# A change to a kernel

A Trainium2 kernel in raw Bass. Each change is traced through the code before it is run; then its result is given, and at the end why.

## The inputs

From the reference program:

~~~python
D_MODEL = 1024
BATCH = 1
SEQ = 1024
DEPTH = 1
DEC_BATCH = 8
DEC_SEQ = 1
PAST_LEN = 8192
PAGE_SIZE = 128
POOL_WIDTH = D_MODEL // 2
POOL_WINDOWS = (2, 4, 8, 16)
N_POOL_GROUPS = len(POOL_WINDOWS)
POOL_GROUP_DIM = POOL_WIDTH // N_POOL_GROUPS
POOL_STATE_LEN = max(POOL_WINDOWS) - 1
N_HEADS = 8
QK_NOPE_DIM = 64
QK_ROPE_DIM = 32
QK_HEAD_DIM = QK_NOPE_DIM + QK_ROPE_DIM
V_HEAD_DIM = 64
MLA_WIDTH = N_HEADS * V_HEAD_DIM
Q_LORA_RANK = 384
KV_LORA_RANK = 256
MIX_WIDTH = POOL_WIDTH + MLA_WIDTH
IN_WIDTH = POOL_WIDTH + Q_LORA_RANK + KV_LORA_RANK + QK_ROPE_DIM
D_FF = 2816
CONV_WIDTH = 3
CONV_STATE_LEN = CONV_WIDTH - 1
ROPE_BASE = 10000.0
RMS_EPS = 1e-6
Q_BLOCK = 128
kernel_name = "hymba_pool_mla_convffn_step"
~~~

The reference program's inputs, by name, type and shape:

~~~text
x_prompt: float32 [1, 1024, 1024]
x_sample: float32 [8, 1, 1024]
cache_ckv: float32 [1, 640, 128, 256]
cache_kpe: float32 [1, 640, 128, 32]
state_pool: float32 [1, 8, 15, 512]
state_conv: float32 [1, 8, 2, 2816]
page_table: int32 [8, 64]
g_mix: float32 [1, 1024]
w_in: float32 [1, 1024, 1184]
g_q_a: float32 [1, 384]
w_uq: float32 [1, 384, 768]
g_qn: float32 [1, 80]
g_kv_a: float32 [1, 256]
w_uk: float32 [1, 256, 8, 64]
g_kn: float32 [1, 80]
w_uv: float32 [1, 256, 8, 64]
w_pool: float32 [1, 4, 128, 128]
s_pool: float32 [1, 512]
g_out: float32 [1, 1024]
w_o: float32 [1, 1024, 1024]
g_ffn: float32 [1, 1024]
w_gate: float32 [1, 1024, 2816]
w_up: float32 [1, 1024, 2816]
conv_w: float32 [1, 3, 2816]
conv_b: float32 [1, 2816]
w_down: float32 [1, 2816, 1024]
~~~

## The kernel

This version passes the check below. Parts that the changes do not touch are left out, as marked.

~~~python
from contextlib import ExitStack
import numpy as np
import concourse.bass as bass
from concourse import mybir
F32 = mybir.dt.float32
F32R = mybir.dt.float32r
I32 = mybir.dt.int32
ALU = mybir.AluOpType
ACT = mybir.ActivationFunctionType
AX = mybir.AxisListType
P = 128
D = 1024
DC = D // P
SEQ = 1024
# ... lines 15 to 17 left out
TOK = SEQ + NB
NT = SEQ // P + 1
PT = NT - 1
# ... lines 21 to 23 left out
NH, DN, DR, DV = 8, 64, 32, 64
# ... lines 25 to 30 left out
FF = 2816
FC = FF // P
# ... lines 33 to 58 left out
    def sem(self, name):
        return SEMAPHORES.alloc(self.nc, f"{self.tag}_{name}")
POST = [(0, 1, 0) for _ in range(NT)]
class Steps:
    def __init__(self, eng, sem, base=None):
        self.eng, self.sem, self.n, self.base = eng, sem, 0, base
# ... lines 65 to 74 left out
def newton_rsqrt(dve, step, out, mean, guess, tmp):
    step(dve.tensor_tensor(tmp, guess, guess, ALU.mult))
    step(dve.tensor_tensor(tmp, tmp, mean, ALU.mult))
    step(dve.tensor_scalar(tmp, tmp, -0.5, 1.5, ALU.mult, ALU.add))
    return dve.tensor_tensor(out, tmp, guess, ALU.mult)
def project_in(nc, io, keep):
# ... lines 81 to 83 left out
    with ExitStack() as stack:
# ... lines 85 to 137 left out
        def _(sp):
# ... lines 139 to 163 left out
            for n, i in enumerate(ORDER):
                if n >= 2 and n + 2 < NT:
                    load_x(n + 2)
                rows = P if i < PT else NB
# ... lines 168 to 170 left out
                sp.dma_start(dst("ckv", RK), ckv_nat[0:rows, n % 2, :]).then_inc(stored_kv[n % 2], 16)
# ... lines 172 to 180 left out
                sp.dma_start(dst("kpe", DR), keep.kpe[0:rows, i, :]).then_inc(stored_pe, 16)
# ... lines 182 to 188 left out
        def _(act):
# ... lines 190 to 219 left out
            def kept(n):
                i = ORDER[n]
                cols = slice(i * P, (i + 1) * P)
# ... lines 223 to 232 left out
                nc.scalar.activation(keep.cqT[:, :, cols], tr[:, bq, 0:RQ].rearrange("p (g t) -> p g t", t=P),
                                     ACT.Copy).then_inc(q_kept, 1)
                act.wait_ge(kv_turned, n + 1)
                nc.scalar.activation(keep.ckvT[:, :, cols], tr[:, bk, 0:RK].rearrange("p (g t) -> p g t", t=P),
# ... lines 237 to 333 left out
        def _(dve):
# ... lines 335 to 338 left out
            def norm_x(n):
                at = slice(n, n + 1)
                dve.wait_ge(gx_done, n + 1)
                step(nc.vector.tensor_scalar(tx[:, at], ssx[:, at], 1.0 / D, EPS, ALU.mult, ALU.add))
# ... lines 343 to 353 left out
            def latents(n):
                b = n % 2
                dve.wait_ge(u_out, n + 1)
                step(nc.vector.tensor_scalar(tl[:, n, 0:1], ssl[:, n, 0:1], 1.0 / RQ, EPS, ALU.mult, ALU.add))
                step(nc.vector.tensor_scalar(tl[:, n, 1:2], ssl[:, n, 1:2], 1.0 / RK, EPS, ALU.mult, ALU.add))
# ... lines 359 to 398 left out
        def _(pool):
# ... lines 400 to 408 left out
            def rotate(n):
# ... lines 410 to 418 left out
                nc.gpsimd.tensor_tensor(keep.kpe[:, i, HR:DR], rot[:, 2, :], rot[:, 3, :], ALU.add).then_inc(roped, 1)
# ... lines 420 to 434 left out
def make_heads(nc, io, keep):
    with ExitStack() as stack:
# ... lines 437 to 464 left out
        T = c.ps("T", [P, 2, 512])
# ... lines 466 to 494 left out
        def _(pe):
            def project(i):
                cols = slice(i * P, (i + 1) * P)
# ... lines 498 to 500 left out
                for k in range(2):
                    nc.tensor.matmul(K[:, i % 2, :], keep.ckvT[:, k, cols], w_uk[:, k, :],
# ... lines 503 to 505 left out
                for k in range(RQ // P):
                    for g in range(2):
                        last = nc.tensor.matmul(Q[:, i % 2, g, 0:4 * DH], keep.cqT[:, k, cols],
                                                w_uq[:, k, g * 4 * DH:(g + 1) * 4 * DH], start=(k == 0), stop=(k == 2))
                last.then_inc(projected, 1)
            def bank(n):
                if n >= 2:
                    pe.wait_ge(unit_out, n - 1)
                return T[:, n % 2, :]
            def turn(i):
                cols = slice(i * P, (i + 1) * P)
                for u in range(5):
# ... lines 518 to 520 left out
                    if u == 0:
                        for k in range(2):
                            last = nc.tensor.matmul(t[:, :], keep.ckvT[:, k, cols], w_uv[:, k, :],
# ... lines 524 to 558 left out
        def _(act):
# ... lines 560 to 581 left out
            def keep_units(i, us):
                for u in us:
# ... lines 584 to 587 left out
                    t = T[:, n % 2, :]
                    heads = t[0:DH, :].rearrange("p (h t) -> p h t", t=P)
                    hs = slice(4 * ((u - 1) % 2), 4 * ((u - 1) % 2) + 4)
                    cols = slice(i * P, (i + 1) * P) if i < PT else slice(SEQ, TOK)
# ... lines 592 to 594 left out
                    elif u < 3:
                        nc.scalar.activation(keep.kT[:, hs, cols], heads[:, :, 0:m], ACT.Copy).then_inc(unit_out, 1)
                    else:
                        if i == 0 and u == 3:
                            act.wait_ge(gains, 1)
                        dst = keep.qT[:, hs, cols] if i < PT else keep.q_new[:, hs, :]
# ... lines 601 to 609 left out
            def keep_pooled(g, j):
# ... lines 611 to 614 left out
                nc.scalar.activation(keep.mixT[:, g, j * F3:(j + 1) * F3], T[:, n % 2, 0:F3], ACT.Copy,
# ... lines 616 to 623 left out
        def _(dve):
            step = Steps(dve, dve_step)
            dve.wait_ge(consts, 16 * NCONST)
            nc.vector.tensor_scalar(keep.index[:], keep.pages[:], float(PAGE // 8), keep.sub_row[:], ALU.mult, ALU.add)
# ... lines 628 to 632 left out
            def sums(i):
                dve.wait_ge(squared, i + 1)
                step(nc.vector.tensor_reduce(ss[:, 0, :], sq_q[:].rearrange("p (h d) -> p h d", d=DH), AX.X, ALU.add))
                step(nc.vector.tensor_reduce(ss[:, 1, :], sq_k[:].rearrange("p (h d) -> p h d", d=DN), AX.X, ALU.add))
                step(nc.vector.tensor_scalar(ss[:, 1, :], ss[:, 1, :], kpe_ss[:, i:i + 1], None, ALU.add))
                nc.vector.tensor_scalar(mean[:], ss[:].rearrange("p a h -> p (a h)"), 1.0 / DH, EPS,
                                        ALU.mult, ALU.add).then_inc(summed, 1)
# ... lines 640 to 657 left out
            def sample_windows():
                dve.wait_ge(state_kept, 1)
                for g, w in enumerate(WINDOWS):
                    last = nc.vector.tensor_reduce(s_sum[:, g, :], keep.usT[:, g, :, HIST + 1 - w:HIST + 1], AX.X, ALU.add)
# ... lines 662 to 679 left out
            step(nc.vector.tensor_reduce(keep.s_own[:], prod, AX.X, ALU.add))
        @block.gpsimd
        def _(pool):
            step = Steps(pool, pool_step)
            pool.wait_ge(consts, 16 * NCONST)
            def rotate(i):
# ... lines 686 to 694 left out
                nc.gpsimd.tensor_tensor(b_, rot[:, 2], rot[:, 3], ALU.add).then_inc(rotated, 1)
                pool.wait_ge(rotated, i + 1)
            def window(g):
                src = keep.uT[:, g, :]
                for j in range(g + 1):
                    w, dst = 1 << j, run[:, j % 2, :]
                    done = 2 * w - 1
                    step(nc.gpsimd.tensor_tensor(dst[:, done:], src[:, done:], src[:, done - w:HIST + SEQ - w], ALU.add))
# ... lines 703 to 713 left out
def attend_prompt(nc, io, keep):
    with ExitStack() as stack:
# ... lines 716 to 723 left out
        T = c.ps("T", [P, 2, 512])
# ... lines 725 to 745 left out
        def _(pe):
# ... lines 747 to 756 left out
            def turn(n):
                for u in range(first_unit[n], first_unit[n + 1]):
# ... lines 759 to 762 left out
                    for j in range(m):
                        last = nc.tensor.transpose(T[:, u % 2, j * P:(j + 1) * P],
# ... lines 765 to 787 left out
        def _(dve):
            dve.wait_ge(mask_in, 16)
            def peak(n):
# ... lines 791 to 793 left out
                nc.vector.tensor_tensor(diag, diag, causal[:], ALU.add).then_inc(masked, 1)
# ... lines 795 to 814 left out
        def keep_unit(u):
            n, a, m = units[u]
            return (pT[:, (n // 2) % 2, n % 2, a * P:(a + m) * P], T[:, u % 2, 0:m * P])
# ... lines 818 to 855 left out
def gather(nc, io, keep, par, b):
    for n in range(CHUNKS):
        s = par * CHUNKS + n
        at = bass.IndirectOffsetOnAxis(ap=keep.index[:, b * CHUNKS + n:b * CHUNKS + n + 1], axis=0)
        for dst, name in ((keep.kpe_slots, "cache_kpe"), (keep.lat, "cache_ckv")):
            rows = io[name][0].rearrange("n (s k) c -> (n s) (k c)", k=8)
            nc.gpsimd.indirect_dma_start(dst[:, s, :], None, rows, at).then_inc(keep.slot_in[s], 16)
def attend_cache(nc, io, keep):
    with ExitStack() as stack:
# ... lines 865 to 922 left out
        def sequences(eng, body, last=None):
# ... lines 924 to 926 left out
        def _(pool):
            def tail(b):
# ... lines 929 to 931 left out
                for n, (a, z) in enumerate(PARTS if b == NB - 1 else ((0, TILES),)):
                    pool.wait_ge(summed, b * TILES + z)
                    pool.wait_ge(pe_summed, b * CHUNKS + z // 8)
                    step(nc.gpsimd.tensor_tensor(mean[:, a:z], ss[:, par, a:z], kss[:, par, a:z].unsqueeze(2)
                                                 .to_broadcast([P, z - a, NH]), ALU.add))
                    nc.gpsimd.tensor_scalar(mean[:, a:z], mean[:, a:z], 1.0 / DH, EPS, ALU.mult, ALU.add)\
# ... lines 938 to 940 left out
                    step(nc.gpsimd.tensor_tensor(raw[:, par, a:z], raw[:, par, a:z], rot[:, par, a:z], ALU.add))
# ... lines 942 to 1129 left out
        def _(dve):
# ... lines 1131 to 1160 left out
            def sums(par, b, n, tiles=(0, 1)):
                for t in tiles:
                    dve.wait_ge(squared, b * TILES + 2 * n + t + 1)
                    nc.vector.tensor_reduce(ss[:, par, 2 * n + t, :], sq[:, t].rearrange("p a (h d) -> p (a h) d", d=DN),
                                            AX.X, ALU.add).then_inc(summed, 1)
                    nc.vector.tensor_copy(raw[:, par, 2 * n + t, :].rearrange("p (a h) -> p a h", a=2),
                                          KK[:, t, :, SCORES[par]]).then_inc(scored, 1)
            def rotary_scores(par, b, n):
# ... lines 1169 to 1173 left out
                nc.vector.tensor_reduce(kss[:, par, 8 * n:8 * n + 8], kpe_sq[:], AX.X, ALU.add)\
                  .then_inc(pe_summed, 1)
            def tail(par, b, n):
# ... lines 1177 to 1189 left out
                elif n == 17:
                    dve.wait_ge(probs_done, b + 1)
                    nc.vector.tensor_reduce(keep.total[:, bass.ds(b, 1), :].rearrange("p o h -> p (o h)"),
                                            probs[:].rearrange("p t h -> p h t"), AX.X, ALU.add)\
# ... lines 1194 to 1207 left out
            nc.vector.tensor_tensor(keep.s_new[0:NB], mine, off, ALU.add)
# ... lines 1209 to 1216 left out
            for s in range(4):
                rows = slice(DR * s, DR * (s + 1))
                last = nc.vector.tensor_copy(keep.q_pe[rows, :, s, :], B[rows].rearrange("p h b -> p b h"))
# ... lines 1220 to 1230 left out
def merge(nc, io, keep):
    with ExitStack() as stack:
# ... lines 1233 to 1260 left out
        OUT = c.ps("OUT", [P, 2, 2, 512])
        SS = c.ps("SS", [P, 2, P])
        T = c.ps("T", [P, 2, 512])
        F = T[:, 0, 0:P].rearrange("p (b c h) -> p b c h", b=NB, c=2)
        L, OT, O = SS[:, 0, 0:NB * NH], OUT[:, 1, 1, 0:4 * NB], T[0:NB, 1, :]
# ... lines 1266 to 1285 left out
        def _(sp):
            def load(i):
# ... lines 1288 to 1296 left out
                else:
                    sp.wait_ge(pad_set, 2)
                    sp.wait_ge(head_stored, 16)
                    with nc.allow_non_contiguous_dma(reason="eight columns of decode tokens"):
# ... lines 1301 to 1311 left out
            with nc.allow_non_contiguous_dma(reason="eight columns of decode tokens"):
# ... lines 1313 to 1324 left out
        def _(pool):
            step = Steps(pool, pool_step)
            for i in range(NT):
                pool.wait_ge(squared, i + 1)
                step(nc.gpsimd.tensor_tensor(sq[:, :, 0:2, :], sq[:, :, 0:2, :], sq[:, :, 2:4, :], ALU.add))
                nc.gpsimd.tensor_tensor(sq[:, :, 0, :], sq[:, :, 0, :], sq[:, :, 1, :], ALU.add).then_inc(chunks_added, 1)
        @block.tensor
        def _(pe):
# ... lines 1333 to 1339 left out
            def turn(i):
                pe.wait_ge(normed, i + 1)
                for u in range(2):
                    if i >= 1:
                        pe.wait_ge(lo_done, 2 * i - 1 + u)
                    for j in range(4):
                        k = 4 * u + j
                        last = nc.tensor.transpose(T[:, u, j * P:(j + 1) * P], h2[:, k * P:(k + 1) * P], keep.ident[:])
# ... lines 1348 to 1368 left out
            for i in range(NT):
                b = i % 2
                pe.wait_ge(m_lo_done, i + 1)
                for a in range(2):
                    if i >= 1:
                        pe.wait_ge(x1_half, 2 * i - 1 + a)
                    for k in range(4 * a, 4 * a + 4):
                        if i == 0:
                            pe.wait_ge(w_lo_done, k + 1)
                        for n, (h, w) in enumerate(((m_hi, w_hi), (m_hi, w_lo), (m_lo, w_hi))):
                            for g in range(2):
                                last = nc.tensor.matmul(OUT[:, a, g, :], h[:, b, k, :], w[:, k, g * 512:(g + 1) * 512],
# ... lines 1381 to 1388 left out
        def _(act):
# ... lines 1390 to 1410 left out
            def hi(i):
                n = P if i < PT else NB
                for u in range(2):
                    act.wait_ge(turned, 2 * i + u + 1)
                    nc.scalar.activation(keep.h_hi[:, 4 * u:4 * u + 4, i * P:i * P + n],
                                         T[:, u, :].rearrange("p (c t) -> p c t", t=P)[:, :, 0:n],
# ... lines 1417 to 1431 left out
        def _(dve):
            step = Steps(dve, dve_step)
            def split(i):
# ... lines 1435 to 1438 left out
                nc.vector.tensor_scalar(mean[:, 0:2], SS[:, :, 0], 1.0 / PW, EPS, ALU.mult, ALU.add).then_inc(averaged, 1)
# ... lines 1440 to 1445 left out
            def add(i, halves):
                b = i % 2
                dve.wait_ge(x_in[b], 16 * (i // 2 + 1))
                for a in halves:
# ... lines 1450 to 1454 left out
                    nc.vector.scalar_tensor_tensor(out=x1[:, b, :], in0=OUT[:, a].rearrange("p g n -> p (g n)"),
                                                   scalar=r_mix[:, b, a:a + 1], in1=x[:, b, :] if a == 0 else x1[:, b, :],
                                                   op0=ALU.mult, op1=ALU.add).then_inc(x1_half, 1)
# ... lines 1458 to 1460 left out
            def norm_x1(i):
                n = P if i < PT else NB
                dve.wait_ge(x_guessed, i + 1)
                step(nc.vector.tensor_scalar(mean[:, 2:3], ssx[:, i:i + 1], 1.0 / D, EPS, ALU.mult, ALU.add))
# ... lines 1465 to 1467 left out
                for u in range(2):
                    dve.wait_ge(hi_done, 2 * i + u + 1)
                    nc.vector.tensor_tensor(keep.h_lo[:, 4 * u:4 * u + 4, i * P:i * P + n],
                                            T[:, u, :].rearrange("p (c t) -> p c t", t=P)[:, :, 0:n],
# ... lines 1472 to 1476 left out
            step(nc.vector.tensor_reduce(total[:], own[:].rearrange("p b h -> p h b"), AX.X, ALU.add))
# ... lines 1478 to 1494 left out
            for i in range(NT):
                add(i, (0,))
                if i + 1 < NT:
                    split(i + 1)
                add(i, (1,))
                norm_x1(i)
def gate_and_up(nc, io, keep):
    with ExitStack() as stack:
# ... lines 1503 to 1508 left out
        taps = c.sb("taps", [P, FC, 20])
        newc = keep.newc
        rows = keep.gT[0:20, FC - 3:FC, :].rearrange("p c t -> p (c t)")[:, 0:FF]
        GU = c.ps("GU", [P, 6, 512])
        T = c.ps("T", [P, FC, 20])
# ... lines 1514 to 1522 left out
        def chunks(eng, body):
            body(0, True, False)
            with eng.Fori(1, FC - 1) as f:
                body(f, False, False)
            body(FC - 1, False, True)
        @block.sync
        def _(sp):
# ... lines 1530 to 1533 left out
            sp.dma_start(rows[0:16, :], io["state_conv"][0].rearrange("b r c -> (b r) c")).then_inc(rows_in, 16)
            sp.dma_start(rows[16:19, :], io["conv_w"][0]).then_inc(rows_in, 16)
            sp.dma_start(rows[19:20, :], io["conv_b"]).then_inc(rows_in, 16)
# ... lines 1537 to 1539 left out
            with sp.Fori(1, FC) as f:
# ... lines 1541 to 1544 left out
        def _(pe):
            def chunk(f, first, last):
                for kind in range(2):
# ... lines 1548 to 1557 left out
                    if first and kind == 0:
                        pe.wait_ge(rows_in, 48)
                        for n in range(FC):
                            ins = nc.tensor.transpose(T[:, n, :], rows[:, n * P:(n + 1) * P], keep.ident[0:20, 0:20])
                        ins.then_inc(turned, 1)
            chunks(pe, chunk)
        @block.scalar
        def _(act):
            def hi(kind, n_in):
                act.wait_ge(raw_in[kind], n_in)
                nc.scalar.activation(w_hi[:, kind], raw[kind], ACT.Copy).then_inc(hi_done[kind], 1)
            hi(0, 16)
            hi(1, 16)
            act.wait_ge(padded, 1)
            def chunk(f, first, last):
                act.wait_ge(ready[0], f + 1)
                if not first:
                    act.wait_ge(convolved, f)
                nc.scalar.activation(gate[:, 2:2 + TOK].rearrange("p (j t) -> p j t", j=3), GU[:, 0:3, 0:F3], ACT.Copy)\
                  .then_inc(gate_copied, 1)
                if not last:
                    hi(0, f * 16 + 32)
                act.wait_ge(convolved, f + 1)
                nc.scalar.activation(sig, acc, ACT.Exp, scale=-1.0).then_inc(exped, 1)
                if not last:
                    act.wait_ge(ready[1], f + 1)
                    hi(1, f * 16 + 32)
            chunks(act, chunk)
        @block.vector
        def _(dve):
            LINKS = 5
            nc.vector.memset(gate[:, 0:2], 0.0).then_inc(padded, 1)
            def lo(kind, f):
                dve.wait_ge(hi_done[kind], f + 1)
                nc.vector.tensor_tensor(w_lo[:, kind], raw[kind], w_hi[:, kind].bitcast(F32),
                                        ALU.subtract).then_inc(lo_done[kind], 1)
            lo(0, 0)
            lo(1, 0)
            dve.wait_ge(turned, 1)
            nc.vector.tensor_copy(taps[:], T[:]).then_inc(kept, 1)
            dve.wait_ge(kept, 1)
            def chunk(f, first, last):
                done = [0]
                def link(ins):
                    ins.then_inc(dve_step, 1)
                    done[0] += 1
                    dve.wait_ge(dve_step, f * LINKS + done[0])
                at = lambda a, z: taps[:, bass.ds(f, 1), a:z].rearrange("p o n -> p (o n)")
                state = taps[:, bass.ds(f, 1), 0:2 * NB].rearrange("p o (b r) -> p (o b) r", r=2)
                if not first:
                    dve.wait_ge(multiplied, f)
                dve.wait_ge(gate_copied, f + 1)
                link(nc.vector.tensor_scalar(acc, gate[:, 2:2 + TOK], at(18, 19), at(19, 20), ALU.mult, ALU.add))
                nc.vector.tensor_scalar(newc[:, bass.ds(f, 1), :].rearrange("p o n -> p (o n)"),
                                        gate[:, SEQ:SEQ + 2 + NB], 1.0, None, ALU.mult)
                for k in (1, 0):
                    nc.vector.scalar_tensor_tensor(out=acc[:, 0:SEQ], in0=gate[:, k:k + SEQ], scalar=at(16 + k, 17 + k),
                                                   in1=acc[:, 0:SEQ], op0=ALU.mult, op1=ALU.add)
                    ins = nc.vector.scalar_tensor_tensor(out=acc[:, SEQ:TOK], in0=state[:, :, k],
                                                         scalar=at(16 + k, 17 + k), in1=acc[:, SEQ:TOK],
                                                         op0=ALU.mult, op1=ALU.add)
                    if k == 1:
                        link(ins)
                    else:
                        ins.then_inc(convolved, 1)
                if not last:
                    lo(0, f + 1)
                dve.wait_ge(convolved, f + 1)
                dve.wait_ge(exped, f + 1)
                link(nc.vector.tensor_scalar(sig, sig, 1.0, None, ALU.add))
                link(nc.vector.reciprocal(sig, sig))
                link(nc.vector.tensor_tensor(acc, acc, sig, ALU.mult))
                dve.wait_ge(ready[1], f + 1)
                nc.vector.tensor_tensor(keep.gT[:, bass.ds(f, 1), :].rearrange("p o (j t) -> p (o j) t", j=3),
                                        acc.rearrange("p (j t) -> p j t", j=3), GU[:, 3:6, 0:F3], ALU.mult)\
                  .then_inc(multiplied, 1)
                if not last:
                    lo(1, f + 1)
            chunks(dve, chunk)
def down(nc, io, keep):
    with ExitStack() as stack:
        c = Ctx(nc, stack, "dn")
# ... lines 1640 to 1647 stand in the diff
        raw = [keep.down_raw[:, 0, :], keep.down_raw[:, 1, :]] + [more[:, n, :] for n in range(RING - 2)]
        w_hi = c.sb("w_hi", [P, 2, D], F32R)
        w_lo = c.sb("w_lo", [P, 2, D], F32R)
        g_hi = c.sb("g_hi", [P, 2, TILE3 * P], F32R)
        g_lo = c.sb("g_lo", [P, 2, TILE3 * P], F32R)
        y = c.sb("y", [P, TILE3, D])
        y_s = c.sb("y_s", [P, QD])
        OUT = c.ps("OUT", [P, TILE3, 2, 512])
        T = c.ps("T", [P, 2, 512])
        w_in = [*keep.down_in, *(c.sem(f"w_in{n}") for n in range(2, RING))]
        x_in = [c.sem(f"x_in{n}") for n in range(TILE3)]
        stored = [c.sem(f"stored{n}") for n in range(TILE3)]
        x_s_in, y_s_set, y_s_stored = c.sem("x_s_in"), c.sem("y_s_set"), c.sem("y_s_stored")
# ... lines 1661 to 1670 stand in the diff
        def uses(t):
            return sum(a + t < z for a, z in RUNS)
        def quarter(n):
            return slice(32 * n, 32 * n + NB), slice(n * QD, (n + 1) * QD)
        @block.sync
        def _(sp):
            for m, (q, f) in enumerate(CHUNKS_ALL):
                if m < 2:
# ... lines 1679 to 1685 stand in the diff
        def _(pool):
            def load_x(q):
                if q == 0:
                    pool.wait_ge(new_kept, len(NEW))
                    pool.dma_start(io["new_conv_prompt"][0, 0], new_rows[0:2, :]).then_inc(new_stored, 16)
                    pool.dma_start(io["new_conv_sample"][0, :, 1, :], new_rows[2:2 + NB, :]).then_inc(new_stored, 16)
                    pool.wait_ge(new_stored, 32)
                a, z = RUNS[q]
                for t in range(z - a):
                    if q >= 1:
                        pool.wait_ge(stored[t], 16 * q)
                    pool.dma_start(y[:, t, :], keep.x_dram[a + t]).then_inc(x_in[t], 16)
                if q == DECODE:
                    pool.wait_ge(y_s_set, 1)
                    for n in range(QUARTERS):
                        rows, cols = quarter(n)
                        pool.dma_start(y_s[rows, :], keep.x_dram[PT, 0:NB, cols]).then_inc(x_s_in, 16)
            def store(q):
                a, z = RUNS[q]
                for t in range(z - a):
                    i = a + t
                    pool.wait_ge(added, i + 1)
                    pool.dma_start(io["y_prompt"][0, i * P:(i + 1) * P, :], y[:, t, :]).then_inc(stored[t], 16)
            for q in range(PASSES):
# ... lines 1710 to 1719 stand in the diff
            pool.wait_ge(y_s_stored, 16 * QUARTERS)
        @block.tensor
        def _(pe):
            def turn_new(u):
                a, z = NEW[u]
                if u >= 2:
                    pe.wait_ge(new_kept, u - 1)
                for f in range(a, z):
                    last = nc.tensor.transpose(T[0:2 + NB, u % 2, (f - a) * P:(f - a + 1) * P], keep.newc[:, f, :],
                                               keep.ident[:])
                last.then_inc(new_turned, 1)
# ... lines 1731 to 1737 stand in the diff
                                            start=(f == 0), stop=(f == FC - 1))
                last.then_inc(used_s, 1)
            for m, (q, f) in enumerate(CHUNKS_ALL):
                a, z = RUNS[q]
                b = m % 2
# ... lines 1743 to 1750 stand in the diff
                        pe.wait_ge(added, (q - 1) * TILE3 + t + 1)
                    for k, (g, w) in enumerate(((g_hi, w_hi), (g_hi, w_lo), (g_lo, w_hi))):
                        for h in range(2):
# ... lines 1754 to 1759 stand in the diff
            def keep_new(us):
                for u in us:
                    a, z = NEW[u]
                    act.wait_ge(new_turned, u + 1)
                    nc.scalar.activation(new_rows[:, a * P:z * P], T[0:2 + NB, u % 2, 0:(z - a) * P], ACT.Copy)\
                      .then_inc(new_kept, 1)
            for m, (q, f) in enumerate(CHUNKS_ALL):
                a, z = RUNS[q]
                b = m % 2
                landed(act, m)
                if m >= 2:
                    act.wait_ge(used, m - 1)
                nc.scalar.activation(w_hi[:, b, :], raw[m % RING], ACT.Copy).then_inc(w_hi_done, 1)
                if m == 0:
                    keep_new((0, 1))
                nc.scalar.activation(g_hi[:, b, 0:(z - a) * P], keep.gT[:, f, a * P:z * P], ACT.Copy).then_inc(g_hi_done, 1)
                if m < 2:
                    keep_new(((2, 3), (4, 5))[m])
        @block.vector
        def _(dve):
# ... lines 1780 to 1786 stand in the diff
            nc.vector.memset(y_s[:], 0.0).then_inc(y_s_set, 1)
# ... lines 1788 to 1804 stand in the diff
def program(nc, io):
    with ExitStack() as stack:
        c = Ctx(nc, stack, "keep")
        keep = Keep()
        SEMAPHORES.taken = []
        keep.mixed_dram = nc.dram_tensor("mixed_scratch", (P, MIX // P, TOK), F32, kind="Internal").ap()
        keep.x_dram = nc.dram_tensor("x_scratch", (NT, P, D), F32, kind="Internal").ap()
        keep.ident = c.sb("ident", [P, P])
        keep.ones = c.sb("ones", [P, P])
        keep.sub_row = c.sb("sub_row", [P, 1])
        keep.fold = c.sb("fold", [P, NH])
        keep.own = c.sb("own", [NB, NB, NH])
        keep.g_out = c.sb("g_out", [P, DC])
        keep.total = c.sb("total", [P, NB, NH])
        keep.ctx = c.sb("ctx", [P, NB, RK])
        keep.q_s = keep.ctx[0:NB].rearrange("p b c -> p (b c)")[:, NH * DH:2 * NH * DH].rearrange("p (h d) -> p h d", h=NH)
        keep.w_uv = c.sb("w_uv", [P, RK // P, NH * DV])
        keep.gate_raw = keep.w_uv[:].rearrange("p c (a n) -> p (c a) n", n=P)
        keep.down_raw = keep.ctx[:].rearrange("p (t a) c -> p t (a c)", t=2)
        with ExitStack() as attention:
            c = Ctx(nc, attention, "attn")
            keep.w_uk = c.sb("w_uk", [P, RK // P, NH * DN])
            keep.s_own = c.sb("s_own", [NB, NH])
            keep.pages = c.sb("pages", [P, PAST // CHUNK * NB], I32)
            keep.index = c.sb("index", [P, PAST // CHUNK * NB], I32)
            keep.q_new = c.sb("q_new", [DH, NH, NB])
            keep.s_new = c.sb("s_new", [P, NB, NH])
            keep.q_pe = c.sb("q_pe", [P, NB, 4, NH])
            keep.qa_hi = c.sb("qa_hi", [P, 2, NB, NH], F32R)
            keep.qa_lo = c.sb("qa_lo", [P, 2, NB, NH], F32R)
            keep.ckv_s = c.sb("ckv_s", [P, RK])
            with ExitStack() as late:
                c = Ctx(nc, late, "late")
                keep.cos = c.sb("cos", [P, NT, HR])
                keep.sin = c.sb("sin", [P, NT, HR])
                keep.kpe = c.sb("kpe", [P, NT, DR])
                keep.room = c.sb("room", [P, NH * TOK])
                keep.qT = keep.room[0:DH, :].rearrange("p (h t) -> p h t", h=NH)
                with ExitStack() as mid:
                    c = Ctx(nc, mid, "mid")
                    keep.uT = c.sb("uT", [P, len(WINDOWS), HIST + SEQ])
                    keep.usT = c.sb("usT", [P, len(WINDOWS), NB, HIST + 1])
                    keep.cqT = c.sb("cqT", [P, RQ // P, NT * P])
                    keep.ckvT = c.sb("ckvT", [P, RK // P, NT * P])
                    project_in(nc, io, keep)
                    keep.kT = c.sb("kT", [DH, NH, SEQ])
                    keep.v = c.sb("v", [P, PT, NH * DV])
                    keep.mixT = c.sb("mixT", [P, MIX // P, TOK])
                    make_heads(nc, io, keep)
                    attend_prompt(nc, io, keep)
            SEMAPHORES.recycle(nc)
            with ExitStack() as decode:
                c = Ctx(nc, decode, "dec")
                keep.lat = c.sb("lat", [P, 2 * CHUNKS, 8 * RK])
                keep.kpe_slots = c.sb("kpe_slots", [P, 2 * CHUNKS, 8 * DR])
                keep.slot_in = [c.sem(f"slot_in{n}") for n in range(2 * CHUNKS)]
                attend_cache(nc, io, keep)
        SEMAPHORES.recycle(nc)
        with ExitStack() as mlp:
            c = Ctx(nc, mlp, "mlp")
            keep.newc = c.sb("newc", [P, FC, 2 + NB])
            keep.gate_in = c.sem("gate_in")
            keep.down_in = [c.sem(f"down_in{n}") for n in range(2)]
            with ExitStack() as hidden:
                far = Ctx(nc, hidden, "mlp")
                keep.h_hi = far.sb("h_hi", [P, DC, TOK], F32R, side="right")
                keep.h_lo = far.sb("h_lo", [P, DC, TOK], F32R, side="right")
                merge(nc, io, keep)
                keep.gT = c.sb("gT", [P, FC, TOK])
                gate_and_up(nc, io, keep)
            down(nc, io, keep)
_OUTS = [
    ("y_prompt", (1, SEQ, D)), ("y_sample", (NB, 1, D)),
    ("new_ckv_prompt", (1, 1, SEQ, RK)), ("new_kpe_prompt", (1, 1, SEQ, DR)),
    ("new_pool_prompt", (1, 1, HIST, PW)), ("new_conv_prompt", (1, 1, 2, FF)),
    ("new_ckv_sample", (1, NB, 1, RK)), ("new_kpe_sample", (1, NB, 1, DR)),
    ("new_pool_sample", (1, NB, HIST, PW)), ("new_conv_sample", (1, NB, 2, FF)),
]
def constants():
    pos = np.zeros((NT, P), np.float32)
# ... lines 1885 to 1906 left out
    arrays, io = {}, {}
# ... lines 1908 to 1910 left out
        io[name] = nc.dram_tensor(f"in_{name}", a.shape, mybir.dt.from_np(a.dtype), kind="ExternalInput").ap()
    for name, shape in _OUTS:
        io[name] = nc.dram_tensor(f"out_{name}", shape, F32, kind="ExternalOutput").ap()
# ... lines 1914 to 1916 left out
~~~

## The check

Each version is built for the chip and then run in the instruction-level simulator with its race detector on. The run must end, and the outputs must be finite and agree with the reference within bounds. A version can fail by a data race, a semaphore race, a deadlock, NaN or inf, wrong values, a read of memory that it has not written, or a refusal by the build. The simulator fills memory that was never written with NaN and refuses most reads of bytes that still belong to an earlier tile.

## Change 1, to the kernel above

~~~diff
--- before.py
+++ after.py
@@ -1640,8 +1640,9 @@
         TILE3 = 3
         RUNS = ((0, 3), (3, 6), (6, 8))
         PASSES = len(RUNS)
-        DECODE = PASSES - 1
+        DECODE = 1
         QUARTERS, QD = 4, D // 4
+        GROUP = 2
         RING = 6
         CHUNKS_ALL = [(q, f) for q in range(PASSES) for f in range(FC)]
         more = c.sb("raw", [P, RING - 2, D])
@@ -1661,10 +1662,11 @@
         w_hi_done, w_lo_done, g_hi_done, g_lo_done = (c.sem("w_hi_done"), c.sem("w_lo_done"), c.sem("g_hi_done"),
                                                       c.sem("g_lo_done"))
         used, used_s, added, added_s = c.sem("used"), c.sem("used_s"), c.sem("added"), c.sem("added_s")
+        finished, s_cleared = c.sem("finished"), c.sem("s_cleared")
         new_rows = y[0:2 + NB].rearrange("p t n -> p (t n)")[:, 0:FF]
         new_turned, new_kept, new_stored = c.sem("new_turned"), c.sem("new_kept"), c.sem("new_stored")
         NEW = [(a, min(a + 4, FC)) for a in range(0, FC, 4)]
-        S_OUT = OUT[:, TILE3 - 1, 0, 0:QD]
+        S_OUT = T[:, 1, 0:QD]
         block = stack.enter_context(nc.Block())
         def landed(eng, m):
             eng.wait_ge(w_in[m % RING], 16 * (m // RING + 1))
@@ -1679,7 +1681,7 @@
                     continue
                 if m >= RING:
                     sp.wait_ge(w_lo_done, m - RING + 1)
-                    if m - RING >= DECODE * FC:
+                    if 0 <= m - RING - DECODE * FC < FC:
                         sp.wait_ge(used_s, m - RING - DECODE * FC + 1)
                 sp.dma_start(raw[m % RING], io["w_down"][0, f * P:(f + 1) * P, :]).then_inc(w_in[m % RING], 16)
         @block.gpsimd
@@ -1710,10 +1712,11 @@
                 if q >= 1:
                     store(q - 1)
                 load_x(q)
-            pool.wait_ge(added_s, 1)
-            for n in range(QUARTERS):
-                rows, cols = quarter(n)
-                pool.dma_start(io["y_sample"][:, 0, cols], y_s[rows, :]).then_inc(y_s_stored, 16)
+                if q == DECODE + 1:
+                    pool.wait_ge(added_s, 1)
+                    for n in range(QUARTERS):
+                        rows, cols = quarter(n)
+                        pool.dma_start(io["y_sample"][:, 0, cols], y_s[rows, :]).then_inc(y_s_stored, 16)
             store(PASSES - 1)
             for t in range(TILE3):
                 pool.wait_ge(stored[t], 16 * uses(t))
@@ -1731,7 +1734,7 @@
             def decode(m, f):
                 landed(pe, m)
                 if f == 0:
-                    pe.wait_ge(added, DECODE * TILE3)
+                    pe.wait_ge(s_cleared, 1)
                 for n in range(QUARTERS):
                     rows, cols = quarter(n)
                     last = nc.tensor.matmul(S_OUT[rows], keep.gT[:, f, SEQ:TOK], raw[m % RING][:, cols],
@@ -1743,8 +1746,9 @@
                 if m < 2:
                     for u in ((0, 1, 2, 3), (4, 5))[m]:
                         turn_new(u)
-                if q == DECODE:
-                    decode(m, f)
+                if q == DECODE and f % GROUP == GROUP - 1:
+                    for n in range(GROUP):
+                        decode(m - GROUP + 1 + n, f - GROUP + 1 + n)
                 pe.wait_ge(g_lo_done, m + 1)
                 for t in range(z - a):
                     if q >= 1 and f == 0:
@@ -1754,6 +1758,8 @@
                             last = nc.tensor.matmul(OUT[:, t, h, :], g[:, b, t * P:(t + 1) * P],
                                                     w[:, b, h * 512:(h + 1) * 512],
                                                     start=(f == 0 and k == 0), stop=(f == FC - 1 and k == 2))
+                    if f == FC - 1 and a + t + 1 < z:
+                        last.then_inc(finished, 1)
                 last.then_inc(used, 1)
         @block.scalar
         def _(act):
@@ -1780,7 +1786,10 @@
             def add(q):
                 a, z = RUNS[q]
                 for t in range(z - a):
-                    dve.wait_ge(used, (q + 1) * FC)
+                    if a + t + 1 < z:
+                        dve.wait_ge(finished, a + t + 1 - q)
+                    else:
+                        dve.wait_ge(used, (q + 1) * FC)
                     dve.wait_ge(x_in[t], 16 * (q + 1))
                     nc.vector.tensor_tensor(y[:, t, :], y[:, t, :], OUT[:, t].rearrange("p z n -> p (z n)"),
                                             ALU.add).then_inc(added, 1)
@@ -1788,17 +1797,21 @@
             for m, (q, f) in enumerate(CHUNKS_ALL):
                 a, z = RUNS[q]
                 b = m % 2
+                if q == 0 and f == 3:
+                    dve.wait_ge(new_kept, len(NEW))
+                    nc.vector.memset(S_OUT, 0.0).then_inc(s_cleared, 1)
                 if q >= 1 and f == 1:
                     add(q - 1)
+                if q == DECODE + 1 and f == 2:
+                    dve.wait_ge(used_s, FC)
+                    dve.wait_ge(x_s_in, 16 * QUARTERS)
+                    nc.vector.tensor_tensor(y_s[:], y_s[:], S_OUT, ALU.add).then_inc(added_s, 1)
                 dve.wait_ge(w_hi_done, m + 1)
                 nc.vector.tensor_tensor(w_lo[:, b, :], raw[m % RING], w_hi[:, b, :].bitcast(F32),
                                         ALU.subtract).then_inc(w_lo_done, 1)
                 dve.wait_ge(g_hi_done, m + 1)
                 nc.vector.tensor_tensor(g_lo[:, b, 0:(z - a) * P], keep.gT[:, f, a * P:z * P],
                                         g_hi[:, b, 0:(z - a) * P].bitcast(F32), ALU.subtract).then_inc(g_lo_done, 1)
-            dve.wait_ge(used_s, FC)
-            dve.wait_ge(x_s_in, 16 * QUARTERS)
-            nc.vector.tensor_tensor(y_s[:], y_s[:], S_OUT, ALU.add).then_inc(added_s, 1)
             add(PASSES - 1)
 class Keep:
     pass
~~~

### Trace

1. The diff in order, all in `down`.
   - Constants: `DECODE` goes from 2 to 1, and `GROUP = 2` is new.
   - Semaphores: `finished` and `s_cleared` are new.
   - `S_OUT` moves from `OUT[:, 2, 0, 0:QD]` to `T[:, 1, 0:QD]`.
   - SP: the `used_s` guard on ring loads becomes a range of FC chunks.
   - Pool: the y_sample stores move into the pass loop at q = 2.
   - PE: decode waits on `s_cleared` instead of `added`, runs two chunks at a time on odd f, and `finished` is raised per tile.
   - DVE: `add` waits on `finished` for every tile but the last of a pass. A memset of `S_OUT` comes at q = 0, f = 3. The `y_s` add moves to q = 2, f = 2.

2. Constants. FC = 22, and RUNS gives three passes, m = 0..21, 22..43 and 44..65. FC is even, so f = 1, 3, ..., 21 covers all 22 decode chunks. At f = 1 (m = 23) the calls are decode(22, 0) and decode(23, 1). At f = 11 they are (32, 10) and (33, 11). At f = 21 they are (42, 20) and (43, 21). Both arguments step together and none is skipped.

3. Can a ring slot be overwritten while decode still needs it? Chunk 22 sits in slot 4. The next load of that slot is m = 28, with `m - RING - DECODE * FC` = 0, so SP waits for `used_s` 1 as well as `w_lo_done` 23. A middle load, m = 38, waits for `used_s` 11, which is decode f = 10. The last guarded load is m = 49 with `used_s` 22; m = 50 replaces chunk 44, which has no decode read. Loads m = 6..27 replace chunks 0..21, also without decode reads. Each slot is covered exactly.

4. Can grouping starve the ring? PE at m = 23 needs `landed` for 22 and 23. Load 23 waits for `w_lo_done` 18 only, since 23 - 6 - 22 is negative. At m = 43, PE needs chunk 43, whose load waits for `w_lo_done` 38 and `used_s` 16. Decode f = 15 finishes at PE's m = 37, well before. For chunk 42, `w_in[0]` must reach 16 * 8 = 128; a later load into slot 0 is m = 48, held by `used_s` 21. No later DMA can contribute to that wait's count.

5. Who else uses PSUM bank `T[:, 1]`? `turn_new` writes it for u = 1, 3, 5, and ACT reads it in `keep_new`. NEW has six units: (0,4), (4,8), ..., (20,22). DVE waits for `new_kept` 6 before its memset. ACT raises the sixth count after reading unit 5, itself after `new_turned` 6, and ACT is strict FIFO. All transposes and reads of T are therefore over. PE touches T again only in decode, from f = 0 on, behind `s_cleared` 1. OUT takes 3 * 2 = 6 banks and T takes 2, so `S_OUT` shares no bank with OUT.

6. Can the DVE wait at m = 3 close a cycle? PE turns units 0..3 at m = 0 and 4..5 at m = 1; the second lot needs PE past `g_lo_done` 1, which DVE gave at m = 0. ACT keeps 4 and 5 at the end of its m = 1, and its m = 1 step needs no DVE work from m = 3. The wait resolves.

7. Are the partitions of `S_OUT` that matmul never names defined? Each quarter writes rows 32n..32n+7 with `start=(f == 0)`, and DVE later reads all 128 partitions. The memset fills all 128 x 256 fp32 words with 0. The Trainium skill's PSUM page says `first_mm` clears bits, not data, and only over the bank and the quadrants written; inactive partitions of a quadrant keep their data. So rows 8..31 of each quadrant stay 0. The four quarters lie in four quadrants, so no start clears another's bits. The f = 0 start overwrites the named rows, and f = 1..21 accumulate. The memset is a 4-byte write by DVE, a legal PSUM writer.

8. The `finished` counts. Increments come at f = 21 where `a + t + 1 < z`: pass 0 gives 1, 2; pass 1 gives 3, 4; pass 2 (tiles 6, 7) gives 5. The waits `a + t + 1 - q` are 1 and 2 for q = 0, 3 + 1 - 1 = 3 and 4 for q = 1, and 6 + 1 - 2 = 5 for q = 2. All match. The last tiles wait for `used` 22, 44 and 66. The last tile's matmul carries only `used`, so no instruction gets both increments.

9. May DVE read `OUT[:, 0]` while PE still writes `OUT[:, 1]`? The tiles are in banks 0-1 and 2-3, so no bank is shared. The Trainium skill's TensorE page states that matmuls complete in program order, so `finished` on a tile's final matmul covers its earlier ones. For the following pass, PE waits for `added` (q-1)*3 + t + 1 before its start: 1, 2, 3 in pass 1 and 4, 5 in pass 2. Tile 2 of pass 1 is read by DVE at m = 45 and nothing writes it in pass 2, since decode no longer lives there.

10. Does the removed `pe.wait_ge(added, DECODE * TILE3)` leave anything uncovered? It guarded the old home in `OUT[:, 2, 0]`. The new home needs only step 5's order.

11. The moved `y_s` add. At m = 46 DVE waits for `used_s` 22, raised at PE's m = 43, and PE needs nothing from DVE's m = 46 to get there. It waits for `x_s_in` 64: `load_x(1)` issues the four quarter loads after `y_s_set`, and 64 is the full total of all four, so no partial count passes it. Those loads come after `stored[t]` 16, from `store(0)`, from `added` 1..3 at DVE's m = 23. No cycle. The add has one PSUM and one SBUF input, both at partition 0.

12. Pool at q = 2: `store(1)` needs `added` 4..6 (DVE m = 45), `load_x(2)` needs `stored` 32 for tiles 0 and 1, then `added_s` 1 comes from m = 46. DVE needs x for pass 2 only in `add(2)`, whose loads are issued before the `added_s` wait. The y_sample stores read `y_s` after its last write, and `y_s_stored` 64 is still awaited at the end. `store(2)` follows the loop.

13. Space and names. No SBUF or PSUM tensor is added; two semaphores are. The allocator's lines are left out, but growth of two is small. `gT[:, f, SEQ:TOK]` was filled by `gate_and_up` and nothing in `down` shown writes it.

14. Weighing. No step left a fault. The riskiest new access is the decode accumulation in `T[:, 1, 0:QD]`, a bank formerly held by the transposes. It is closed by `dve.wait_ge(new_kept, len(NEW))` before the memset and `pe.wait_ge(s_cleared, 1)` before decode f = 0. The ring reuse is closed by the `used_s` range guard. The forecast is a pass.

Verdict before the run: it passes the check (chance of passing: 92 in 100).

### Result

The version passed the check. It also gave the right result on a Trainium2 chip.

## Why change 1 passed

A near version read memory that it had not written, or went out of bounds:

~~~text
RuntimeError: Attempt to read data for psum tensor dn_T (id: 19) accessed memory that's potentially conflicting with
  - ca_CT (line 58, 
~~~

From that version to this one:

~~~diff
--- before.py
+++ after.py
@@ -1663,5 +1663,5 @@
                                                       c.sem("g_lo_done"))
         used, used_s, added, added_s = c.sem("used"), c.sem("used_s"), c.sem("added"), c.sem("added_s")
-        finished = c.sem("finished")
+        finished, s_cleared = c.sem("finished"), c.sem("s_cleared")
         new_rows = y[0:2 + NB].rearrange("p t n -> p (t n)")[:, 0:FF]
         new_turned, new_kept, new_stored = c.sem("new_turned"), c.sem("new_kept"), c.sem("new_stored")
@@ -1735,5 +1735,5 @@
                 landed(pe, m)
                 if f == 0:
-                    pe.wait_ge(new_kept, len(NEW))
+                    pe.wait_ge(s_cleared, 1)
                 for n in range(QUARTERS):
                     rows, cols = quarter(n)
@@ -1798,4 +1798,7 @@
                 a, z = RUNS[q]
                 b = m % 2
+                if q == 0 and f == 3:
+                    dve.wait_ge(new_kept, len(NEW))
+                    nc.vector.memset(S_OUT, 0.0).then_inc(s_cleared, 1)
                 if q >= 1 and f == 1:
                     add(q - 1)
~~~

The easiest place to break was the new home of the decode sums. `S_OUT` is now `T[:, 1, 0:QD]`, and DVE's `nc.vector.tensor_tensor(y_s[:], y_s[:], S_OUT, ALU.add)` reads all 128 partitions of it. The transposes write only `T[0:2 + NB, ...]`, rows 0 to 9, and the decode matmuls write `slice(32 * n, 32 * n + NB)`, 8 rows per quadrant. The other 94 rows have no writer except `nc.vector.memset(S_OUT, 0.0)`.

The near version lacks that memset and lets PE start decode after `new_kept`. Its message names a read of `dn_T` over bytes that still belonged to `ca_CT`. The reader is likely this add, since the missing memset is what covers the rest of its rows.

The rule comes from the message and the code: in the simulator, each row that DVE reads must be written under the current tensor. The PSUM skill page adds that a matmul leaves the data in a quadrant's inactive partitions untouched, so it does not fill them. The memset runs after `dve.wait_ge(new_kept, len(NEW))`, when the transposes and ACT's reads are over, and before decode through `s_cleared`. In the earlier kernel `S_OUT` lay in `OUT[:, TILE3 - 1, 0, 0:QD]`, where the 128-row matmuls of earlier passes had written every row.

The trace in hindsight. The forecast was right. Step 7 decided it: it asked whether the rows no decode matmul names are defined, and closed that with the memset over 128 x 256 words. Step 5 supplied the order against the transposes. Recounted: ring guards 1, 11 and 22 for loads 28, 38 and 49; `finished` waits 1, 2, 3, 4, 5; `used` 22, 44, 66; DVE's decode add at m = 46. Step 14 put the risk in the accumulation and cited the two waits, though the near version shows the full-height read as the weak point; step 7 had already covered it. Step 13 rested on the left-out allocator lines, and the result settles that the two extra semaphores fit.

To carry over. When a PSUM accumulator moves to another bank, compare the rows its reader spans with the rows written there under that tensor; a full-height read of partly written quadrants needs the remaining rows written under that tensor, here by a clear, ordered after the bank's old users and before the first matmul.
